# A change to a kernel

A Trainium2 kernel in raw Bass. Each change is traced through the code before it is run; then its result is given, and at the end why.

## The inputs

From the reference program:

~~~python
D_MODEL = 2048
BATCH = 1
SEQ = 256
DEPTH = 1
N_BRANCH = 4
BRANCH_W = D_MODEL // N_BRANCH
NSA_HEADS = 8
NSA_KV_GROUPS = 2
NSA_HEAD_DIM = BRANCH_W // NSA_HEADS
CMP_LEN = 32
CMP_STRIDE = 16
SLC_BLOCK = 64
SLC_TOP_N = 16
WIN = 512
Q_BLOCK = 128
S5_GROUP = 16
S5_GROUPS = BRANCH_W // S5_GROUP
S5_STATE = 64
POOL_WINDOWS = (2, 4, 8, 16)
POOL_GROUPS = len(POOL_WINDOWS)
POOL_GROUP = BRANCH_W // POOL_GROUPS
RET_HEADS = 4
RET_HEAD_DIM = BRANCH_W // RET_HEADS
RET_CHUNK = 128
D_FF = 4 * D_MODEL
PLE_DIM = 256
NORM_EPS = 1e-6
NEG_INF = -1e30
FORCE_BONUS = 1e4
NSA_Q_COLS = NSA_HEADS * NSA_HEAD_DIM
NSA_KV_COLS = 6 * NSA_KV_GROUPS * NSA_HEAD_DIM
NSA_GATE_COLS = 3 * NSA_HEADS
SPLIT_SIZES = (NSA_Q_COLS, NSA_KV_COLS, NSA_GATE_COLS, BRANCH_W, BRANCH_W,
               BRANCH_W, BRANCH_W, BRANCH_W, BRANCH_W, N_BRANCH * D_MODEL)
IN_COLS = sum(SPLIT_SIZES)
kernel_name = "hybrid_nsa_s5_pool_retention_block"
~~~

The reference program's inputs, by name, type and shape:

~~~text
x: float32 [1, 256, 2048]
p: float32 [1, 1, 256, 256]
g_mix: float32 [1, 2048]
w_in: float32 [1, 2048, 12568]
w_cmp_k: float32 [1, 32, 64, 64]
w_cmp_v: float32 [1, 32, 64, 64]
s5_a_re: float32 [1, 32, 64]
s5_a_im: float32 [1, 32, 64]
s5_log_dt: float32 [1, 32]
s5_b_re: float32 [1, 32, 64, 16]
s5_b_im: float32 [1, 32, 64, 16]
s5_c_re: float32 [1, 32, 16, 64]
s5_c_im: float32 [1, 32, 16, 64]
s5_d: float32 [1, 512]
s5_w_glu: float32 [1, 512, 1024]
pool_w: float32 [1, 4, 128, 128]
pool_scale: float32 [1, 512]
w_branch: float32 [1, 4, 512, 2048]
w_out: float32 [1, 2048, 2048]
g_mlp: float32 [1, 2048]
w_mlp_up: float32 [1, 2048, 8192]
w_mlp_down: float32 [1, 8192, 2048]
w_ple_gate: float32 [1, 2048, 2048]
w_ple_proj: float32 [1, 256, 2048]
g_final: float32 [2048]
~~~

## The kernel

This version passes the check below. Parts that the changes do not touch are left out, as marked.

~~~python
import math
from contextlib import ExitStack
import numpy as np
import concourse.bass as bass
from concourse import mybir
F32 = mybir.dt.float32
F32R = mybir.dt.float32r
ALU = mybir.AluOpType
ACT = mybir.ActivationFunctionType
AX_X = mybir.AxisListType.X
P = 128
D = 2048
S = 256
TT = S // P
KT = D // P
CW = 512
TK = 2
NCH = D // CW
TPU = KT // TK
BW = D // 4
NH, NG, DH = 8, 2, 64
R = NH // NG
NCMP = (S - 32) // 16 + 1
CP = 32
RH, RD = 4, 128
SG, SN, SC = 32, 64, 16
ST = SG * SN // P
TH = P
EPS = 1e-6
NEG = -1e30
# ... lines 31 to 39 stand in the diff
RK0 = RQ0 + BW
RV0 = RK0 + BW
RG0 = RV0 + BW
ZS = RG0 + BW
NZ = -(-ZS // CW)
ZLAST = ZS - (NZ - 1) * CW
U_MG = NZ
U_GP = U_MG + 4 * NCH
# ... lines 48 to 60 left out
TP_RET, TP_GLU, TP_M = 0, 1, 2
TP_H = TP_M + NCH
TP_FF = TP_H + NCH
TP_P = TP_FF + NFG * NCH
X_LOADS = [(0, TPU - 1), (1, 1)]
X_SQUARES = [(0, TPU - 1), (1, 2)]
X_SCALED = 4
RING = 4
# ... lines 69 to 75 stand in the diff
A_U5 = A_RS[-1] + 1
A_RQUAD = A_U5 + 2
A_S5 = [A_RQUAD + 2 + 7 * n + (11 if n >= 4 else 0) for n in range(8)]
A_END = 4 * NCH * TPU
def hybrid_layer(nc, a, out):
    ctx = ExitStack()
    with ctx:
        offset = [-(-nc.sbuf_base // 32) * 32]
        names = [0]
        def at(off, shape, dt=F32):
            names[0] += 1
            return nc.alloc_sbuf_tensor_at(f"sb{names[0]}", [P, *shape], dt, offset=off).ap()
        def size(shape):
            return 4 * int(np.prod(shape))
        class Region:
            def __init__(self, off, nbytes):
                self.off, self.end = off, off + nbytes
            def __call__(self, *shape, dt=F32):
                off, self.off = self.off, -(-(self.off + size(shape)) // 32) * 32
                assert self.off <= self.end, (self.off, self.end)
                return at(off, shape, dt)
# ... lines 97 to 100 left out
        KB = 1024
        always = Region(*region(54 * KB))
        ra = region(32 * KB)
        rb = region(32 * KB)
        rc = region(ZS * 2 * 4)
# ... lines 106 to 109 left out
        ident = always(P)
        g_mix = always(KT)
        g_mlp = always(KT)
# ... lines 113 to 120 left out
        u_hi, u_lo = r(KT, S, dt=F32R), r(KT, S, dt=F32R)
        r = Region(*ra)
        v_hi, v_lo = r(KT, S, dt=F32R), r(KT, S, dt=F32R)
        r = Region(*rb)
        o_hi, o_lo = r(KT, S, dt=F32R), r(KT, S, dt=F32R)
        r = Region(*rb)
        f_hi, f_lo = r(KT, S, dt=F32R), r(KT, S, dt=F32R)
        r = Region(*rc)
        z = r(TT, ZS)
        r = Region(*rc)
        m_hi, m_lo = r(KT, S, dt=F32R), r(KT, S, dt=F32R)
        r = Region(*rd)
        xin = r(TT, D)
        xt = r(KT, S)
# ... lines 135 to 142 left out
        w_cmp = m(32, P)
        kv_ct = m(NG, S)
        m = Region(rd[0], 8 * KB)
        rot = m(2, TT, P)
        rtmp = m(BW)
        m = Region(mix_at, mix_end - mix_at)
        band = m(4, 2, S)
        w_pool = m(4, P)
        pool_s = m(4)
# ... lines 152 to 163 stand in the diff
        cmask = m(2, TT, CP)
        tri = m(P)
        prob = m(2, 6 * P)
        prob_t = m(2, 6 * P)
        stat = m(NH, 16)
        cstat = m(4, TT, NH)
        m = Region(mix_at, mix_end - mix_at)
        decay = m(RH, 3 * P)
# ... lines 172 to 180 left out
        rot_c = [at(rb[0] + size((4, S)), [8, TH]), m(8, TH)]
        rot_s = [at(rb[0] + size((KT + 4, S)), [8, TH]), m(8, TH)]
# ... lines 183 to 185 left out
        top = (mix_end - size((2, 4, P))) // 32 * 32
        assert m.off <= top
        s5_b = [s5_b0, at(top, [2, 4, P])]
# ... lines 189 to 194 left out
        junk = at(rd[0], [D])
# ... lines 196 to 200 left out
        h = at(gates_off, [TT, D])
        pgate = at(rb[0], [4, TT * CW])
        g_fin = at(rc[0], [D])
        psum = [ctx.enter_context(nc.psum_tensor(f"ps{i}", [P, 2 * CW], F32)) for i in range(4)]
        acc = psum[:2]
        aux = psum[2:]
# ... lines 207 to 225 left out
        cmp_in = sem("cmp_in")
# ... lines 227 to 240 left out
        out_act = sem("out_act")
        out_sem = sem("out_stored")
        ssq_done = sem("ssq_done")
        var_done = sem("var_done")
        std_done = sem("std_done")
        rstd_done = sem("rstd_done")
        pt_hi = sem("pt_hi")
        pt_lo = sem("pt_lo")
# ... lines 249 to 255 stand in the diff
            "s5_dt s5_arg s5_exp s5_th s5_sin u5_tr u5_sb bu_done bu_used sh_done c_done y5_done y5_gelu y5_hi y5_lo "
            "glu_done sq_done merged_done").split()}
        C = CW
        def cols(w, r0, c0, width=C):
            rows = slice(r0, r0 + TK * P) if isinstance(r0, int) else bass.ds(r0, TK * P)
            cs = slice(c0, c0 + width) if isinstance(c0, int) else bass.ds(c0, width)
            return w[rows, cs].rearrange("(k p) n -> p k n", p=P)
        def load_tile(sp, u, j, src, width=C):
# ... lines 264 to 266 left out
            sp.dma_start(raw[:, s, :].rearrange("p (k n) -> p k n", k=TK)[:, :, 0:width], src)\
                .then_inc(raw_in[s], 16)
        def split_hi(act, u, j):
# ... lines 270 to 274 left out
            act.activation(whi[:, j % RING, :], raw[:, j % RING, :], ACT.Copy).then_inc(hi_done, 1)
# ... lines 276 to 281 left out
        def products(pe, u, j, g, par, x_hi, x_lo, kt, first, last, width=C):
            if first:
# ... lines 284 to 287 left out
            for k in range(TK):
                w_h = whi[:, s, k * C:k * C + width]
                w_l = wlo[:, s, k * C:k * C + width]
                for tt in range(TT):
                    o = acc[par][:, tt * C:tt * C + width]
                    xh = x_hi[:, kt + k, tt * P:(tt + 1) * P]
                    xl = x_lo[:, kt + k, tt * P:(tt + 1) * P]
                    pe.matmul(o, xh, w_h, start=first and k == 0, stop=False)
                    pe.matmul(o, xh, w_l, start=False, stop=False)
                    mm = pe.matmul(o, xl, w_h, start=False, stop=last and k == TK - 1)
            mm.then_inc(tile_used, 1)
        def group_ready(eng, u, j):
            eng.wait_ge(tile_used, u * TPU + (j + 1))
        def quad_in(pe, n, par, src):
            if not isinstance(n, int) or n >= 2:
                pe.wait_ge(tp_lo, n - 1)
            for k in range(4):
                for tt in range(TT):
                    mm = pe.transpose(aux[par][:, k * S + tt * P:k * S + (tt + 1) * P], src(k, tt), ident[:, :])
            mm.then_inc(tp_in, 1)
        def quad_hi(act, n, par, dst, scale=None):
            act.wait_ge(tp_in, n + 1)
            if scale is None:
                act.activation(dst.rearrange("p k t -> p (k t)"), aux[par][:, :], ACT.Copy).then_inc(tp_hi, 1)
                return
            for k in range(4):
                i = act.activation(dst[:, k, :], aux[par][:, k * S:(k + 1) * S], ACT.Copy, scale=scale[:, k:k + 1])
            i.then_inc(tp_hi, 1)
        def quad_lo(v, n, par, dst, hi, scale=None):
            v.wait_ge(tp_hi, n + 1)
            if scale is None:
# ... lines 319 to 321 left out
            for k in range(4):
                i = v.scalar_tensor_tensor(out=dst[:, k, :], in0=aux[par][:, k * S:(k + 1) * S],
                                           scalar=scale[:, k:k + 1], in1=hi[:, k, :].bitcast(F32),
# ... lines 325 to 330 left out
            def until(n):
                while at_tile[0] < min(n, A_END):
                    step(at_tile[0])
                    at_tile[0] += 1
# ... lines 335 to 338 left out
        def _(sp):
            sp.dma_start(g_mix[:, :], a["g_mix"]).then_inc(g_in, 16)
            for i in range(NZ):
# ... lines 342 to 350 left out
                if i == 1:
                    sp.dma_start(s5p[:, :, :], a["s5p"]).then_inc(const_in, 16)
                    sp.dma_start(ident[:, :], a["ident"]).then_inc(const_in, 16)
                    sp.dma_start(g_mlp[:, :], a["g_mlp"]).then_inc(const_in, 16)
                    sp.dma_start(s5_d[:, :], a["s5_d"]).then_inc(const_in, 16)
                    sp.dma_start(p_raw[:, :, :], a["pt"].rearrange("(k p) t -> p k t", p=P)).then_inc(p_in, 16)
                if i == 3:
# ... lines 358 to 363 stand in the diff
                if i == 5:
                    sp.dma_start(w_pool[:, :, :], a["w_pool"].rearrange("g c d -> c g d")).then_inc(pool_in, 16)
            def gate_tile(t):
                i, j = t // TPU, t % TPU
                load_tile(sp, U_MG + i, j, cols(a["w_in"], j * TK * P, ZS + (i % 4) * D + (i // 4) * C))
                if j == LOADED and i:
                    gate_store(i - 1)
# ... lines 371 to 374 left out
            until(A_QTR + LOADED)
            sp.wait_ge(sg["pool_lo"], 1)
            sp.wait_ge(sg["cmp_sum"], 1)
            sp.dma_start(cmask[:, :, :, :], a["cmask"]).then_inc(mask_in, 16)
            sp.dma_start(tri[:, :], a["tri"]).then_inc(mask_in, 16)
# ... lines 380 to 393 left out
            for j in range(TPU):
                if j < 4:
                    src = cols(a["w_glu"], (j % 2) * TK * P, (1 - j // 2) * C)
                else:
                    src = cols(a["w_pp"], 0, (j - 4) * C)
                load_tile(sp, U_GP, j, src)
# ... lines 400 to 439 left out
        def _(pe):
# ... lines 441 to 459 left out
            until(A_BAND)
# ... lines 461 to 463 left out
            for g in range(4):
                pe.matmul(aux[0][:, g * S:(g + 1) * S], z[:, 0, PL0 + g * P:PL0 + (g + 1) * P],
                          band[:, g, 0, :], start=True, stop=False)
                mm = pe.matmul(aux[0][:, g * S + P:(g + 1) * S], z[:, 1, PL0 + g * P:PL0 + (g + 1) * P],
                               band[:, g, 1, P:S], start=False, stop=True)
            mm.then_inc(sg["pool_band"], 1)
            for g in range(NG):
                for tt in range(TT):
                    mm = pe.transpose(aux[1][:, g * S + tt * P:g * S + (tt + 1) * P],
                                      z[:, tt, KV0 + g * P:KV0 + (g + 1) * P], ident[:, :])
            mm.then_inc(sg["cmp_tr"], 1)
            until(A_POOL)
            pe.wait_ge(sg["pool_copied"], 1)
# ... lines 477 to 531 stand in the diff
            for g in range(NG):
                for tt in range(TT):
                    o = (g * TT + tt) * P
                    mm = pe.transpose(aux[1][:, o:o + P], pc[:, tt, g * R:(g + 1) * R, :], ident[:, :])
            mm.then_inc(sg["pc_tr"], 1)
            for hd in range(NH):
                until(A_HEAD[hd] + 3)
                pe.wait_ge(sg["sc_scaled"], hd + 1)
                if hd == 0:
                    pe.wait_ge(sg["pc_sb"], 1)
                if hd >= 1:
                    pe.wait_ge(sg["pt_sb"], 2 * hd)
                blocks = [(i, b) for i in range(2) for b in range(3)]
# ... lines 545 to 572 stand in the diff
            for k in range(4):
                for tt in range(TT):
                    mm = pe.transpose(aux[0][:, k * S + tt * P:k * S + (tt + 1) * P],
                                      z[:, tt, RQ0 + k * P:RQ0 + (k + 1) * P], ident[:, :])
            mm.then_inc(sg["rq_tr"], 1)
            for k in range(4):
                for tt in range(TT):
                    mm = pe.transpose(aux[1][:, k * S + tt * P:k * S + (tt + 1) * P],
                                      z[:, tt, RK0 + k * P:RK0 + (k + 1) * P], ident[:, :])
            mm.then_inc(sg["rk_tr"], 1)
# ... lines 583 to 607 left out
            for k in range(4):
                for tt in range(TT):
                    mm = pe.transpose(aux[0][:, k * S + tt * P:k * S + (tt + 1) * P],
                                      z[:, tt, S50 + k * P:S50 + (k + 1) * P], ident[:, :])
            mm.then_inc(sg["u5_tr"], 1)
# ... lines 613 to 617 left out
            def s5_inputs(n):
# ... lines 619 to 623 left out
                for i in range(4):
                    for im in range(2):
                        o = im * C + i * P
                        mm = pe.matmul(aux[0][:, o:o + P], s5_b[q % 2][:, im, i, :], u5_t[:, q, hf * P:(hf + 1) * P],
                                       start=True, stop=True)
                mm.then_inc(sg["bu_done"], 1)
            def s5_outputs(n):
# ... lines 631 to 637 left out
                for i in range(4):
                    o = aux[1][32 * i:32 * i + 32, (q % 2) * C + hf * P:(q % 2) * C + (hf + 1) * P]
                    pe.matmul(o, s5_c[:, 0, 4 * q + i, :], vr[:, i, :], start=True, stop=False)
                    mm = pe.matmul(o, s5_c[:, 1, 4 * q + i, :], vi[:, i, :], start=False, stop=True)
                mm.then_inc(sg["c_done"], 1)
# ... lines 643 to 683 left out
            def mlp_group(g, first, final):
                for n in range(2 * NCH):
                    up = n < NCH
                    for j in range(TPU):
                        if first and n == 0 and j in (0, TPU - 2):
# ... lines 689 to 693 left out
                        if first and n == 0 and j == 3:
# ... lines 695 to 715 left out
        def _(act):
            act.wait_ge(zeros_done, 1)
            act.activation(rstd[:, 0, 0:1], z[:, 0, 0:1], ACT.Copy)
            act.wait_ge(g_in, 16)
            def x_high(j):
                act.wait_ge(xt_in[j], 16)
                for k in range(TK * j, TK * (j + 1)):
                    i = act.activation(u_hi[:, k, :], xt[:, k, :], ACT.Copy, scale=g_mix[:, k:k + 1])
                i.then_inc(x_hi, 1)
            def leave(i):
                group_ready(act, i, TPU - 1)
                width = C if i < NZ - 1 else ZLAST
                act.activation(z[:, 0, i * C:i * C + width], acc[i % 2][:, 0:width], ACT.Copy,
                               scale=rstd[:, 0, 0:1]).then_inc(grp_free, 1)
# ... lines 730 to 732 left out
            for i in range(NZ):
# ... lines 734 to 748 left out
                if i == 2:
                    act.wait_ge(const_in, 64)
                    act.activation(small[:, 0, :], s5p[:, 2, :], ACT.Exp).then_inc(sg["s5_dt"], 1)
                if i == 3:
                    act.wait_ge(sg["s5_arg"], 1)
                    act.activation(small[:, 2, :], small[:, 1, :], ACT.Exp).then_inc(sg["s5_exp"], 1)
# ... lines 755 to 758 left out
            def gate_tile(t):
                i, j = t // TPU, t % TPU
                split_hi(act, U_MG + i, j + AHEAD)
                if j == TPU - 1:
# ... lines 763 to 765 left out
                    for tt in range(TT):
                        act.activation(gstage[:, i % 2, tt * C:(tt + 1) * C],
                                       acc[(G_MG + i) % 2][:, tt * C:(tt + 1) * C],
                                       ACT.Sigmoid, scale=rstd[:, 0, tt:tt + 1]).then_inc(grp_free, 1)
            until = interleaved(gate_tile)
            until(A_BAND)
            act.wait_ge(sg["pool_band"], 1)
            act.activation(pool_t[:, :, :].rearrange("p g t -> p (g t)"), aux[0][:, :], ACT.Copy)\
                .then_inc(sg["pool_copied"], 1)
            until(A_POOL)
            act.wait_ge(sg["pool_mixed"], 1)
# ... lines 777 to 791 stand in the diff
            for hd in range(NH):
                until(A_HEAD[hd] + 1)
                act.wait_ge(sg["sc_max"], hd + 1)
# ... lines 795 to 811 stand in the diff
                    act.wait_ge(sg["nsa_lo"], hd // 4 + 1)
            until(A_RTR)
            act.wait_ge(sg["rq_tr"], 1)
            act.activation(rq_t[:, :, :].rearrange("p k t -> p (k t)"), aux[0][:, :], ACT.Copy).then_inc(sg["rq_sb"], 1)
            act.wait_ge(sg["rk_tr"], 1)
            act.activation(rk_t[:, :, :].rearrange("p k t -> p (k t)"), aux[1][:, :], ACT.Copy).then_inc(sg["rk_sb"], 1)
            until(A_RTR + 1)
            act.activation(rgate[:, :, :], z[:, :, RG0:RG0 + BW], ACT.Silu).then_inc(sg["rgate_done"], 1)
# ... lines 820 to 834 left out
            act.activation(u5_t[:, :, :].rearrange("p k t -> p (k t)"), aux[0][:, :], ACT.Copy).then_inc(sg["u5_sb"], 1)
            for q in range(4):
# ... lines 837 to 840 left out
                act.activation(y_hi[:, q, :], y5[:, :], ACT.Copy).then_inc(sg["y5_hi"], 1)
            act.wait_ge(p_in, 16)
            act.wait_ge(sg["bu_done"], 4 * TT)
            act.activation(p_hi[:, :, :], p_raw[:, :, :], ACT.Copy).then_inc(pt_hi, 1)
# ... lines 845 to 869 left out
            def mlp_group(g, first, final):
                for n in range(2 * NCH):
                    u = g * (2 * NCH) + (U_FF + n)
                    for j in range(TPU):
# ... lines 874 to 876 left out
                        if first and n == 0 and j == 4:
# ... lines 878 to 883 left out
                        if first and n == 0 and j == TPU - 1:
# ... lines 885 to 889 left out
                    if n < NCH:
                        group_ready(act, u, TPU - 1)
                        for tt in range(TT):
                            act.activation(relu[n % 2][:, tt * C:(tt + 1) * C],
                                           acc[(G_FF + n) % 2][:, tt * C:(tt + 1) * C], ACT.Relu,
                                           scale=rstd[:, 1, tt:tt + 1]).then_inc(grp_free, 1)
# ... lines 896 to 921 left out
            for n in range(NCH):
                hc = h[:, 1, n * C:(n + 1) * C]
                act.activation(hc, hc, ACT.Copy, scale=rstd[:, 2, 1:2]).then_inc(out_act, 1)
# ... lines 925 to 928 left out
        def _(v):
            done = [0]
            def link(ins):
                done[0] += 1
                ins.then_inc(dve, 1)
                v.wait_ge(dve, done[0])
            def mean_square(n):
                v.wait_ge(ssq_done, TT * (n + 1))
                v.tensor_scalar(ssq[:, n, :], ssq[:, n, :], 1.0 / D, EPS, ALU.mult, ALU.add).then_inc(var_done, 1)
# ... lines 938 to 941 left out
            def s5_angles():
# ... lines 943 to 946 left out
                link(v.tensor_scalar(sm(4), sm(3), 1.0 / (2 * math.pi), magic, ALU.mult, ALU.add))
                link(v.tensor_scalar(sm(4), sm(4), -magic, None, ALU.add))
# ... lines 949 to 951 left out
                src = 3
                for part in (p1, p2, p3):
                    link(v.scalar_tensor_tensor(out=sm(5), in0=sm(4), scalar=-part, in1=sm(src), op0=ALU.mult, op1=ALU.add))
                    src = 5
                top = float(np.nextafter(np.float32(math.pi), np.float32(0)))
# ... lines 957 to 959 left out
                v.tensor_scalar(sm(7), sm(7), -1.0, math.pi / 2, ALU.mult, ALU.add).then_inc(sg["s5_th"], 1)
            def s5_numerator():
# ... lines 962 to 964 left out
                link(v.tensor_scalar(sm(10), sm(10), -1.0, None, ALU.add))
# ... lines 966 to 968 left out
                link(v.tensor_tensor(sm(14), sm(12), sm(13), ALU.add))
                link(v.reciprocal(sm(14), sm(14)))
            def s5_coefficients():
                link(v.tensor_tensor(sm(12), sm(10), s5p[:, 0, :], ALU.mult))
                link(v.tensor_tensor(sm(13), sm(11), s5p[:, 1, :], ALU.mult))
                link(v.tensor_tensor(sm(12), sm(12), sm(13), ALU.add))
# ... lines 975 to 981 left out
            def s5_power(k):
                c0, s0, c1, s1 = (20 + 2 * k + i for i in range(4))
                link(v.tensor_tensor(sm(12), sm(c0), sm(c0), ALU.mult))
                link(v.tensor_tensor(sm(13), sm(s0), sm(s0), ALU.mult))
                link(v.tensor_tensor(sm(c1), sm(12), sm(13), ALU.subtract))
                link(v.tensor_tensor(sm(12), sm(c0), sm(s0), ALU.mult))
                link(v.tensor_scalar(sm(s1), sm(12), 2.0, None, ALU.mult))
            def s5_double(half, k, parts=("cos", "sin")):
                c, s_ = rot_c[half], rot_s[half]
                n = 2 ** k
                pw = lambda i: small[:, i, 8 * half:8 * half + 8].rearrange("p (i o) -> p i o", o=1)\
                    .to_broadcast([P, 8, n])
                ck, sk = pw(20 + 2 * k), pw(21 + 2 * k)
                a_, b_ = s5_tmp[:, 0, :, 0:n], s5_tmp[:, 1, :, 0:n]
                if half:
# ... lines 997 to 1004 left out
                if "sin" in parts:
                    link(v.tensor_tensor(a_, c[:, :, 0:n], sk, ALU.mult))
                    link(v.tensor_tensor(b_, s_[:, :, 0:n], ck, ALU.mult))
                    link(v.tensor_tensor(s_[:, :, n:2 * n], a_, b_, ALU.add))
# ... lines 1009 to 1039 left out
                        s5_double(0, j + 2)
                    if i == 7 and 3 <= j < 7:
                        s5_double(0, 5 + (j - 3) // 2, ("sin", "cos")[j % 2])
                if i:
                    leave(i)
                if i == 2:
                    s5_angles()
            def gate_tile(t):
# ... lines 1048 to 1053 stand in the diff
            v.wait_ge(sg["pool_hi"], 4)
            for g in range(4):
                i = v.scalar_tensor_tensor(out=o_lo[:, 8 + g, :], in0=aux[0][:, g * S:(g + 1) * S],
                                           scalar=pool_s[:, g:g + 1], in1=o_hi[:, 8 + g, :].bitcast(F32),
                                           op0=ALU.mult, op1=ALU.subtract)
# ... lines 1059 to 1087 stand in the diff
                                    cstat[:, 0, tt, :].rearrange("p (h o) -> p h o", o=1).to_broadcast([P, NH, CP]),
# ... lines 1089 to 1095 stand in the diff
            link(v.tensor_reduce(cstat[:, 1, :, :], pc[:, :, :, :], AX_X, ALU.add))
            link(v.tensor_scalar(cstat[:, 2, :, :], cstat[:, 1, :, :], 1e-30, None, ALU.max))
            link(v.reciprocal(cstat[:, 3, :, :], cstat[:, 2, :, :]))
            v.wait_ge(sg["ngate_done"], 1)
            link(v.tensor_tensor(cstat[:, 2, :, :], cstat[:, 3, :, :], ngate[:, :, 0:NH], ALU.mult))
            for tt in range(TT):
                i = v.tensor_tensor(pc[:, tt, :, :], pc[:, tt, :, :],
                                    cstat[:, 2, tt, :].rearrange("p (h o) -> p h o", o=1).to_broadcast([P, NH, CP]),
# ... lines 1104 to 1106 left out
            until(A_PCT)
            v.wait_ge(sg["pc_tr"], 1)
            v.tensor_copy(pc_t[:, :, :, :].rearrange("p g t q -> p (g t q)"), aux[1][:, 0:C]).then_inc(sg["pc_sb"], 1)
            def rotate(i):
                c0, tt = (RQ0, RK0)[i // 2], i % 2
                x = z[:, tt, c0:c0 + BW]
                heads = x.rearrange("p (h d) -> p h d", h=RH)
                sw = x.rearrange("p (h i two) -> p h i two", h=RH, two=2)[:, :, :, ::-1]
                cs = rot[:, 0, tt:tt + 1, :].to_broadcast([P, RH, P])
                sn = rot[:, 1, tt:tt + 1, :].to_broadcast([P, RH, P])
                link(v.tensor_tensor(rtmp[:, :].rearrange("p (h i two) -> p h i two", h=RH, two=2), sw,
                                     sn.rearrange("p h (i two) -> p h i two", two=2), ALU.mult))
                link(v.tensor_tensor(heads, heads, cs, ALU.mult))
                v.tensor_tensor(x, x, rtmp[:, :], ALU.add).then_inc(sg["rot_done"], 1)
# ... lines 1121 to 1131 stand in the diff
                v.wait_ge(sg["sc_exp"], 4 * hd + 4)
                link(v.reciprocal(stat[:, hd, 8:12], stat[:, hd, 4:8]))
                for n, tt in enumerate((1, 0)):
                    link(v.tensor_tensor(stat[:, hd, 12 + 2 * n:14 + 2 * n], stat[:, hd, 8 + 2 * n:10 + 2 * n],
                                         ngate[:, tt, NH + hd % 2 * R + hd // 2:3 * NH:NH], ALU.mult))
                for n, (o, w) in enumerate(((0, S), (S, S), (C, P), (C + P, P))):
                    i = v.tensor_scalar(prob[:, hd % 2, o:o + w], prob[:, hd % 2, o:o + w], stat[:, hd, 12 + n:13 + n],
                                        None, ALU.mult)
# ... lines 1140 to 1165 left out
            v.tensor_scalar(rstat[:, 0, :], rstat[:, 0, :], 1.0 / RD, EPS, ALU.mult, ALU.add).then_inc(sg["ry_var"], 1)
# ... lines 1167 to 1179 left out
            def s5_sum(q):
# ... lines 1181 to 1183 left out
                v.scalar_tensor_tensor(out=y5[:, :], in0=u5_t[:, q, :], scalar=s5_d[:, q:q + 1],
                                       in1=aux[1][:, (q % 2) * C:(q % 2) * C + S], op0=ALU.mult, op1=ALU.add)\
# ... lines 1186 to 1191 left out
            by_state = lambda i: sm(i).rearrange("p (i o) -> p i o", o=1).to_broadcast([P, ST, 32])
# ... lines 1193 to 1200 left out
            link(v.tensor_tensor(c_im, wide(sr), wide(si), ALU.add))
            A3 = lambda x: x[:, :, :]
            for n in range(4 * TT):
# ... lines 1204 to 1223 left out
                link(v.tensor_tensor(A3(vr), A3(t1), A3(t2), ALU.add))
# ... lines 1225 to 1232 left out
                for i in range(4):
                    r_ = small[:, 2, 4 * q + i:4 * q + i + 1].to_broadcast([P, TH])
                    for src, dst, st in ((vr, sr, 34), (vi, si, 35)):
                        init = 0.0 if hf == 0 else small[:, st, i:i + 1]
                        link(v.tensor_tensor_scan(dst[:, i, :], r_, src[:, i, :], init, ALU.mult, ALU.add))
# ... lines 1238 to 1251 left out
                if hf == 0:
                    hr, hi_ = vr[:, :, TH - 1], vi[:, :, TH - 1]
                    c1, s1 = small[:, 20, 4 * q:4 * q + 4], small[:, 21, 4 * q:4 * q + 4]
                    a_, b_ = small[:, 36, 0:4], small[:, 37, 0:4]
                    link(v.tensor_tensor(a_, hr, c1, ALU.mult))
                    link(v.tensor_tensor(b_, hi_, s1, ALU.mult))
                    link(v.tensor_tensor(small[:, 34, 0:4], a_, b_, ALU.add))
                    link(v.tensor_tensor(a_, hr, s1, ALU.mult))
# ... lines 1260 to 1292 left out
            for n in range(NCH):
                for j in range(TPU):
                    split_lo(v, U_BR + n, j + AHEAD)
                    if j % 2 == 1:
# ... lines 1297 to 1306 left out
                        else:
# ... lines 1308 to 1310 left out
                            link(v.tensor_tensor(merged[:, :], merged[:, :], prodt[:, :], ALU.add))
# ... lines 1312 to 1314 left out
            def add_residual(n, par):
                hc = h[:, :, n * C:(n + 1) * C]
                v.tensor_tensor(hc, acc[par][:, :].rearrange("p (t n) -> p t n", t=TT), hc, ALU.add)\
# ... lines 1318 to 1329 left out
            def mlp_group(g, first, final):
                for n in range(2 * NCH):
                    u = g * (2 * NCH) + (U_FF + n)
                    for j in range(TPU):
# ... lines 1334 to 1337 left out
                        if first and n == 0 and j == 4:
                            hidden_lo(NCH - 1)
                        if first and n == 0 and j == TPU - 1:
# ... lines 1341 to 1360 left out
            for n in range(NCH):
# ... lines 1362 to 1369 left out
                for tt in range(TT):
# ... lines 1371 to 1374 left out
                    v.tensor_tensor(hc, hc, ga, ALU.add).then_inc(h_done, 1)
            v.wait_ge(last_ssq, TT * NCH)
            link(v.tensor_reduce(ssq[:, 2, :], ssq_last[:, :, :], AX_X, ALU.add))
            v.tensor_scalar(ssq[:, 2, :], ssq[:, 2, :], 1.0 / D, EPS, ALU.mult, ALU.add).then_inc(var_done, 1)
# ... lines 1379 to 1385 left out
def band_matrix():
    t = np.arange(S)
    out = np.zeros((S, 4, S), np.float32)
# ... lines 1389 to 1391 left out
    return np.ascontiguousarray(out.reshape(TT, P, 4, S).transpose(1, 2, 0, 3))
def rotation():
    angle = np.repeat(1.0 / 10000.0 ** np.linspace(0.0, 1.0, RD // 2), 2)
    angle = np.arange(S)[:, None] * angle[None, :]
    sign = np.where(np.arange(RD) % 2 == 0, -1.0, 1.0)
    both = np.stack([np.cos(angle), np.sin(angle) * sign]).reshape(2, TT, P, RD)
    return np.ascontiguousarray(both.transpose(2, 0, 1, 3).astype(np.float32))
def decays():
    gamma = 1.0 - 2.0 ** (-5.0 - np.arange(RH))
    rel = np.arange(S)[None, :] - np.arange(P)[:, None]
    d = np.where(rel >= 0, gamma[:, None, None] ** np.maximum(rel, 0), 0.0) * RD ** -0.5
    d = np.concatenate([d, d[:, :, :P]], axis=2)
    return np.ascontiguousarray(d.transpose(1, 0, 2).astype(np.float32))
def compressed_mask():
    t, n = np.arange(S)[:, None], np.arange(CP)[None, :]
# ... lines 1407 to 1412 stand in the diff
    import concourse.bacc as bacc
    from concourse.bass_utils import run_bass_kernel_spmd
    f32 = np.float32
    x, p = np.asarray(x), np.asarray(p)
    def by_partition(v):
        return np.ascontiguousarray(np.asarray(v).reshape(-1, P).T)
    def states(v):
        return np.asarray(v)[0].reshape(ST, P).T
    w_cmp = np.zeros((P, 32, P), f32)
    w_cmp[:DH, :, :DH] = np.asarray(w_cmp_k)[0].transpose(1, 0, 2)
    w_cmp[DH:, :, DH:] = np.asarray(w_cmp_v)[0].transpose(1, 0, 2)
    s5_b = np.zeros((4, 4, 2, SC, 2, 4, 2, SN), f32)
    s5_c = np.zeros((2, SN, 2, ST, 2, SC), f32)
    for im, (b, c) in enumerate(((s5_b_re, s5_c_re), (s5_b_im, s5_c_im))):
        b = np.asarray(b)[0].reshape(4, 4, 2, SN, SC)
        c = np.asarray(c)[0].reshape(ST, 2, SC, SN)
        for j in range(2):
            for i in range(4):
                s5_b[:, i, j, :, im, i, j, :] = b[:, i, j].transpose(0, 2, 1)
            s5_c[j, :, im, :, j, :] = c[:, j].transpose(2, 0, 1)
# ... lines 1433 to 1440 stand in the diff
    arrays = {
        "x": x[0], "xt": x[0].T, "pt": p[0, 0].T,
        "g_mix": by_partition(g_mix), "g_mlp": by_partition(g_mlp),
        "g_final": np.broadcast_to(np.asarray(g_final)[None, :], (P, D)),
        "w_in": w_in, "w_mix": w_in[:, order], "w_glu": np.asarray(s5_w_glu)[0], "w_pp": np.asarray(w_ple_proj)[0],
        "w_branch": w_branch, "w_out": np.asarray(w_out)[0],
        "w_up": np.asarray(w_mlp_up)[0], "w_down": np.asarray(w_mlp_down)[0], "w_pg": np.asarray(w_ple_gate)[0],
        "w_pool": np.asarray(pool_w)[0], "pool_scale": by_partition(pool_scale), "w_cmp": w_cmp,
# ... lines 1449 to 1455 stand in the diff
    aps = {k[3:]: nc.dram_tensor(k, v.shape, mybir.dt.from_np(v.dtype), kind="ExternalInput").ap()
           for k, v in arrays.items()}
    out = nc.dram_tensor("out", (S, D), F32, kind="ExternalOutput").ap()
    hybrid_layer(nc, aps, out)
    r = run_bass_kernel_spmd(nc, [arrays], core_ids=[0])
    return r.results[0]["out"].reshape(1, S, D)
~~~

## The check

Each version is built for the chip and then run in the instruction-level simulator with its race detector on. The run must end, and the outputs must be finite and agree with the reference within bounds. A version can fail by a data race, a semaphore race, a deadlock, NaN or inf, wrong values, a read of memory that it has not written, or a refusal by the build. The simulator fills memory that was never written with NaN and refuses most reads of bytes that still belong to an earlier tile.

## Change 1, to the kernel above

~~~diff
--- before.py
+++ after.py
@@ -31,9 +31,9 @@
 FF = 4 * D
 NFG = FF // D
 PD = 256
-Q0 = 0
-KV0 = Q0 + NH * DH
-NG0 = KV0 + 6 * NG * DH
+KV0 = 0
+Q0 = KV0 + 6 * NG * DH
+NG0 = Q0 + NH * DH
 S50 = NG0 + 3 * NH
 PL0 = S50 + BW
 RQ0 = PL0 + BW
@@ -69,7 +69,7 @@
 AHEAD = RING - 1
 WARM = 4
 LOADED = 7
-A_BAND, A_POOL, A_QTR, A_KTR, A_CS, A_PCT = 2, 4, 7, 8, 9, 13
+A_BAND, A_POOL, A_SEL, A_QTR, A_KTR, A_CS, A_PCT = 2, 4, 6, 7, 8, 9, 13
 A_HEAD = [14 + 4 * i for i in range(NH)]
 A_RTR = A_HEAD[-1] + 5
 A_RS = [A_RTR + 2 + i for i in range(RH)]
@@ -152,12 +152,13 @@
         pool_t = m(4, S)
         s5_tmp = m(2, 8, TH // 2)
         m = Region(mix_at, mix_end - mix_at)
-        q_t = m(4, S)
-        k_t = m(2, S)
-        kvc = m(NG, R, CP)
-        xg = m(NG, P)
-        xk = m(P)
-        kc_t = m(CP)
+        q_t = m(NH + 1, S)
+        k_t = m(NG, S)
+        o_tail = size((12, S))
+        cmp_sel = at(rb[0] + o_tail, [2 * NG, P])
+        cmp_part = at(rb[0] + o_tail + size((2 * NG, P)), [2, 3 * DH])
+        xg = at(rb[0] + size((KT, S)) + o_tail, [NH, DH])
+        kc_t = at(rb[0] + size((KT, S)) + o_tail + size((NH, DH)), [NG, CP])
         pc = m(TT, NH, CP)
         pc_t = m(NG, TT, P)
         ngate = m(TT, 3 * NH)
@@ -249,7 +250,7 @@
         dve = sem("dve_step")
         sg = {n: sem(n) for n in (
             "pool_band pool_copied pool_mixed pool_hi pool_lo "
-            "cmp_tr cmp_copied cmp_sum cmp_sb xg_tr xg_sb kc_tr kc_sb q_tr q_sb k_tr k_sb "
+            "cmp_tr cmp_copied cmp_sum cmp_sb xg_zero xg_sum xg_sb q_tr q_sb k_tr k_sb "
             "ngate_done cs_done cs_sub cs_exp pc_done pc_tr pc_sb "
             "sc_done sc_max sc_exp sc_scaled pt_tr pt_sb pv_done nsa_hi nsa_lo "
             "rot_done rq_tr rq_sb rk_tr rk_sb rs_done rs_dec ry_done ry_ssq ry_var ry_std rgate_done ret_done "
@@ -358,6 +359,7 @@
                     sp.wait_ge(x_lo, TPU)
                     sp.wait_ge(ssq_done, TT)
                     sp.dma_start(w_cmp[:, :, :], a["w_cmp"]).then_inc(cmp_in, 16)
+                    sp.dma_start(cmp_sel[:, :, :], a["cmp_sel"]).then_inc(cmp_in, 16)
                     sp.dma_start(pool_s[:, :], a["pool_scale"]).then_inc(pool_in, 16)
                 if i == 4:
                     sp.dma_start(band[:, :, :, :], a["band"]).then_inc(pool_in, 16)
@@ -477,55 +479,74 @@
             for g in range(4):
                 mm = pe.matmul(aux[0][:, g * S:(g + 1) * S], w_pool[:, g, :], pool_t[:, g, :], start=True, stop=True)
             mm.then_inc(sg["pool_mixed"], 1)
-            pe.wait_ge(cmp_in, 16)
+            pe.wait_ge(cmp_in, 32)
             pe.wait_ge(sg["cmp_copied"], 1)
-            o = aux[1][:, C:C + NG * NCMP].rearrange("p (g n) -> p g n", g=NG)
-            for l in range(32):
-                mm = pe.matmul(o, w_cmp[:, l, :], kv_ct[:, :, l:l + 16 * (NCMP - 1) + 1:16],
-                               start=l == 0, stop=l == 31)
+            for b0 in range(0, 16, 4):
+                for i in range(4):
+                    mm = pe.matmul(aux[1][32 * i:32 * i + 32, C:C + 2 * P], kv_ct[:, :, b0 + i:S:16],
+                                   w_cmp[:, b0 + i:32:16, :], start=b0 == 0, stop=b0 == 12)
             mm.then_inc(sg["cmp_sum"], 1)
+            until(A_SEL)
+            pe.wait_ge(sg["cmp_sb"], 1)
+            for g in range(NG):
+                for i in range(2):
+                    pe.matmul(aux[1][:, g * DH:(g + 1) * DH], cmp_sel[:, 2 * g + i, :], cmp_part[:, i, P:P + DH],
+                              start=i == 0, stop=i == 1)
+            for g in range(NG):
+                for i in range(2):
+                    mm = pe.matmul(aux[1][:, P + g * CP:P + (g + 1) * CP], cmp_part[:, i, 0:P],
+                                   cmp_sel[:, 2 * g + i, 0:CP], start=i == 0, stop=i == 1)
+            mm.then_inc(sg["xg_sum"], 1)
+            def q_pairs(c0, o):
+                for tt in range(TT):
+                    mm = pe.transpose(o[:, tt * P:(tt + 1) * P], z[:, tt, c0:c0 + P], ident[:, :])
+                return mm
+            def q_block(hd, half):
+                return hd // 2 if half == hd % 2 else NH // 2 + (hd + 1) // 2
             until(A_QTR)
             pe.wait_ge(sg["pool_lo"], 1)
             for k in range(4):
-                for tt in range(TT):
-                    mm = pe.transpose(aux[0][:, k * S + tt * P:k * S + (tt + 1) * P],
-                                      z[:, tt, Q0 + k * P:Q0 + (k + 1) * P], ident[:, :])
+                mm = q_pairs(Q0 + k * P, aux[0][:, k * S:(k + 1) * S])
             mm.then_inc(sg["q_tr"], 1)
-            pe.wait_ge(sg["cmp_sb"], 1)
-            for g in range(NG):
-                mm = pe.transpose(aux[1][:, g * P:(g + 1) * P], kvc[:, g, :, :], ident[:, :])
-            mm.then_inc(sg["xg_tr"], 1)
             until(A_KTR)
-            pe.wait_ge(sg["xg_sb"], 1)
-            pe.transpose(aux[1][:, C:C + CP], xk[0:CP, :], ident[0:CP, 0:CP]).then_inc(sg["kc_tr"], 1)
-            pe.wait_ge(sg["q_sb"], 1)
-            for i in range(2):
-                c0 = KV0 + (2 + 2 * i) * P
-                for tt in range(TT):
-                    o = i * S + tt * P
-                    mm = pe.transpose(aux[0][:, o:o + P], z[:, tt, c0:c0 + P], ident[:, :])
-            mm.then_inc(sg["k_tr"], 1)
-            until(A_CS)
-            pe.wait_ge(sg["kc_sb"], 1)
             for g in range(NG):
                 for tt in range(TT):
-                    for rr in range(R):
-                        o = g * C + (tt * R + rr) * CP
-                        mm = pe.matmul(aux[1][:, o:o + CP], q_t[g * DH:(g + 1) * DH, rr, tt * P:(tt + 1) * P],
-                                       kc_t[g * DH:(g + 1) * DH, :], start=True, stop=True)
-            mm.then_inc(sg["cs_done"], 1)
-            pe.wait_ge(sg["k_sb"], 1)
+                    o = C + g * S + tt * P
+                    mm = pe.transpose(aux[1][:, o:o + P], z[:, tt, KV0 + (2 + g) * P:KV0 + (3 + g) * P], ident[:, :])
+            mm.then_inc(sg["k_tr"], 1)
+            q_pairs(Q0 + 4 * P - DH, aux[1][:, S:2 * S])
+            pe.wait_ge(sg["q_sb"], 1)
+            for k in range(4):
+                mm = q_pairs(Q0 + k * P - DH, aux[0][:, k * S:(k + 1) * S])
+            mm.then_inc(sg["q_tr"], 1)
+            def cmp_scores(rr):
+                for g in range(NG):
+                    for tt in range(TT):
+                        o = tt * C + (g * R + rr) * CP
+                        mm = pe.matmul(aux[1][:, o:o + CP],
+                                       q_t[tt * DH:(tt + 1) * DH, q_block(2 * rr + g, tt), tt * P:(tt + 1) * P],
+                                       kc_t[tt * DH:(tt + 1) * DH, g, :], start=True, stop=True)
+                return mm
             def scores(hd):
-                lo = DH * (hd % 2)
                 if hd >= 1:
                     pe.wait_ge(sg["sc_exp"], 4 * hd)
                 for tt in (1, 0):
+                    n = (tt + 1) * P
                     for i in range(2):
-                        n = (tt + 1) * P
-                        o = (0 if tt else C) + i * n
-                        mm = pe.matmul(aux[0][:, o:o + n], q_t[lo:lo + DH, hd // 2, tt * P:(tt + 1) * P],
-                                       k_t[lo:lo + DH, i, 0:n], start=True, stop=True)
+                        o = i * C + (0 if tt else S)
+                        mm = pe.matmul(aux[0][:, o:o + n],
+                                       q_t[i * DH:(i + 1) * DH, q_block(hd, i), tt * P:(tt + 1) * P],
+                                       k_t[i * DH:(i + 1) * DH, hd % 2, 0:n], start=True, stop=True)
                 mm.then_inc(sg["sc_done"], 1)
+            until(A_CS)
+            pe.wait_ge(sg["xg_sb"], 1)
+            pe.wait_ge(sg["k_sb"], 1)
+            pe.wait_ge(sg["q_sb"], 2)
+            cmp_scores(0)
+            cmp_scores(1)
+            until(A_CS + 1)
+            cmp_scores(2)
+            cmp_scores(3).then_inc(sg["cs_done"], 1)
             scores(0)
             until(A_PCT)
             pe.wait_ge(sg["pc_done"], 1)
@@ -545,28 +566,29 @@
                 for n, (i, b) in enumerate(blocks):
                     src = prob[:, hd % 2, :]
                     s0 = 4 * P + i * P if b == 0 else i * 2 * P + (b - 1) * P
-                    o = aux[1][:, n * P:(n + 1) * P] if n < 4 else aux[0][:, C + 2 * P + (n - 4) * P:C + 2 * P + (n - 3) * P]
+                    o = aux[1][:, n * P:(n + 1) * P] if n < 4 else aux[0][:, (n - 4) * C + 3 * P:(n - 3) * C]
                     mm = pe.transpose(o, src[:, s0:s0 + P], ident[:, :])
                 mm.then_inc(sg["pt_tr"], 1)
                 until(A_HEAD[hd] + 4)
                 pe.wait_ge(sg["pt_sb"], 2 * hd + 2)
                 if hd + 1 < NH:
                     scores(hd + 1)
-                lo = DH * (hd % 2)
-                g = hd % 2
-                if hd == 4:
+                if hd % 2 == 0:
+                    continue
+                rr = hd // 2
+                if rr == 2:
                     pe.wait_ge(sg["nsa_lo"], 1)
-                o = aux[1][lo:lo + DH, C + (hd // 2 % 2) * S:C + (hd // 2 % 2 + 1) * S]
-                first = True
+                o = [aux[1][g * DH:(g + 1) * DH, C + rr % 2 * S:C + (rr % 2 + 1) * S] for g in range(NG)]
                 for i in range(2):
-                    v0 = KV0 + (3 + 2 * i) * P + g * DH
                     for kt in range(2):
-                        b = prob_t[:, hd % 2, (3 * i + 2 * kt) * P:(3 * i + 2 + kt) * P]
-                        pe.matmul(o[:, kt * P:S], z[:, kt, v0:v0 + DH], b, start=first, stop=False)
-                        first = False
-                rr = hd // 2
-                pe.matmul(o, xg[rr * CP:(rr + 1) * CP, g, DH:P], pc_t[rr * CP:(rr + 1) * CP, g, :, :],
-                          start=False, stop=True).then_inc(sg["pv_done"], 1)
+                        for g in range(NG):
+                            v0 = KV0 + (4 + i) * P + g * DH
+                            pe.matmul(o[g][:, kt * P:S], z[:, kt, v0:v0 + DH],
+                                      prob_t[:, g, (3 * i + 2 * kt) * P:(3 * i + 2 + kt) * P],
+                                      start=i == 0 and kt == 0, stop=False)
+                for g in range(NG):
+                    mm = pe.matmul(o[g], xg[:, 2 * rr + g, :], pc_t[:, g, :, :], start=False, stop=True)
+                mm.then_inc(sg["pv_done"], 1)
             until(A_RTR)
             pe.wait_ge(sg["nsa_lo"], 2)
             pe.wait_ge(sg["rot_done"], 4)
@@ -777,15 +799,20 @@
             for g in range(4):
                 act.activation(o_hi[:, 8 + g, :], aux[0][:, g * S:(g + 1) * S], ACT.Copy, scale=pool_s[:, g:g + 1])\
                     .then_inc(sg["pool_hi"], 1)
+            def q_heads(half):
+                act.wait_ge(sg["q_tr"], half + 1)
+                if half:
+                    act.activation(q_t[:, NH, :], aux[1][:, S:2 * S], ACT.Copy, scale=DH ** -0.5)
+                act.activation(q_t[:, 4 * half:4 * half + 4, :].rearrange("p k t -> p (k t)"), aux[0][:, :], ACT.Copy,
+                               scale=DH ** -0.5).then_inc(sg["q_sb"], 1)
             until(A_QTR)
-            act.wait_ge(sg["q_tr"], 1)
-            act.activation(q_t[:, :, :].rearrange("p k t -> p (k t)"), aux[0][:, :], ACT.Copy, scale=DH ** -0.5)\
-                .then_inc(sg["q_sb"], 1)
+            q_heads(0)
             until(A_KTR)
             act.wait_ge(sg["k_tr"], 1)
-            act.activation(k_t[:, :, :].rearrange("p k t -> p (k t)"), aux[0][:, 0:2 * S], ACT.Copy).then_inc(sg["k_sb"], 1)
+            act.activation(k_t[:, :, :].rearrange("p k t -> p (k t)"), aux[1][:, C:2 * C], ACT.Copy).then_inc(sg["k_sb"], 1)
+            q_heads(1)
             act.activation(ngate[:, :, :], z[:, :, NG0:NG0 + 3 * NH], ACT.Sigmoid).then_inc(sg["ngate_done"], 1)
-            until(A_CS + 2)
+            until(A_CS + 3)
             act.wait_ge(sg["cs_sub"], 1)
             act.activation(pc[:, :, :, :].rearrange("p t h n -> p (t h n)"),
                            pc[:, :, :, :].rearrange("p t h n -> p (t h n)"), ACT.Exp).then_inc(sg["cs_exp"], 1)
@@ -795,17 +822,20 @@
                 if hd >= 2:
                     act.wait_ge(sg["pt_tr"], hd - 1)
                 for n, (o, w) in enumerate(((0, S), (S, S), (C, P), (C + P, P))):
-                    act.activation(prob[:, hd % 2, o:o + w], aux[0][:, o:o + w], ACT.Exp, bias=stat[:, hd, n:n + 1],
+                    src = n % 2 * C + n // 2 * S
+                    act.activation(prob[:, hd % 2, o:o + w], aux[0][:, src:src + w], ACT.Exp, bias=stat[:, hd, n:n + 1],
                                    accum_out=stat[:, hd, 4 + n:5 + n]).then_inc(sg["sc_exp"], 1)
                 until(A_HEAD[hd] + 3)
                 act.wait_ge(sg["pt_tr"], hd + 1)
                 if hd >= 2:
-                    act.wait_ge(sg["pv_done"], hd - 1)
+                    act.wait_ge(sg["pv_done"], hd // 2)
                 act.activation(prob_t[:, hd % 2, 0:C], aux[1][:, 0:C], ACT.Copy).then_inc(sg["pt_sb"], 1)
-                act.activation(prob_t[:, hd % 2, C:6 * P], aux[0][:, C + S:2 * C], ACT.Copy).then_inc(sg["pt_sb"], 1)
+                act.activation(prob_t[:, hd % 2, C:6 * P].rearrange("p (i k) -> p i k", i=2),
+                               aux[0][:, :].rearrange("p (i k) -> p i k", i=2)[:, :, 3 * P:4 * P], ACT.Copy)\
+                    .then_inc(sg["pt_sb"], 1)
                 if hd % 4 == 3:
                     until(A_HEAD[hd] + 4)
-                    act.wait_ge(sg["pv_done"], hd + 1)
+                    act.wait_ge(sg["pv_done"], hd // 2 + 1)
                     k = hd // 4 * 2
                     act.activation(o_hi[:, k:k + 2, :].rearrange("p k t -> p (k t)"), aux[1][:, C:2 * C], ACT.Copy)\
                         .then_inc(sg["nsa_hi"], 1)
@@ -1048,6 +1078,7 @@
                 split_lo(v, U_MG + t // TPU, t % TPU + AHEAD)
             until = interleaved(gate_tile)
             until(A_BAND)
+            v.memset(xg[:, :, :], 0.0).then_inc(sg["xg_zero"], 1)
             v.wait_ge(sg["cmp_tr"], 1)
             v.tensor_copy(kv_ct[:, :, :].rearrange("p g t -> p (g t)"), aux[1][:, 0:NG * S]).then_inc(sg["cmp_copied"], 1)
             until(A_POOL)
@@ -1059,29 +1090,27 @@
             i.then_inc(sg["pool_lo"], 1)
             v.wait_ge(sg["cmp_sum"], 1)
             v.wait_ge(sg["pool_lo"], 1)
-            link(v.memset(kvc[:, :, :, :], 0.0))
-            for g in range(NG):
-                src = aux[1][:, C + g * NCMP:C + (g + 1) * NCMP].rearrange("p (o n) -> p o n", o=1)
-                i = v.tensor_copy(kvc[:, g, :, 0:NCMP], src.to_broadcast([P, R, NCMP]))
-            i.then_inc(sg["cmp_sb"], 1)
-            until(A_QTR)
-            v.wait_ge(sg["xg_tr"], 1)
-            v.tensor_copy(xg[:, :, :].rearrange("p g e -> p (g e)"), aux[1][:, 0:NG * P])
-            v.tensor_copy(xk[0:CP, :].rearrange("p (g e) -> p g e", g=NG),
-                          aux[1][0:CP, 0:NG * P].rearrange("p (g e) -> p g e", g=NG)[:, :, 0:DH]).then_inc(sg["xg_sb"], 1)
-            until(A_KTR)
-            v.wait_ge(sg["kc_tr"], 1)
-            v.tensor_copy(kc_t[:, :], aux[1][:, C:C + CP]).then_inc(sg["kc_sb"], 1)
-            until(A_CS)
+            for i in range(2):
+                k = aux[1][:, C + i * P:C + i * P + DH].rearrange("p (o e) -> p o e", o=1)
+                v.tensor_copy(cmp_part[:, i, 0:P].rearrange("p (o e) -> p o e", o=2), k.to_broadcast([P, 2, DH]))
+            v.tensor_copy(cmp_part[:, :, P:P + DH],
+                          aux[1][:, C:C + 2 * P].rearrange("p (a e) -> p a e", a=2)[:, :, DH:P]).then_inc(sg["cmp_sb"], 1)
+            until(A_SEL)
+            v.wait_ge(sg["xg_sum"], 1)
+            v.wait_ge(sg["xg_zero"], 1)
+            for rr in range(R):
+                rows = slice(rr * CP, (rr + 1) * CP)
+                v.tensor_copy(xg[rows, 2 * rr:2 * rr + 2, :].rearrange("p g e -> p (g e)"), aux[1][rows, 0:NG * DH])
+            v.tensor_copy(kc_t[:, :, :].rearrange("p g n -> p (g n)"), aux[1][:, P:P + NG * CP]).then_inc(sg["xg_sb"], 1)
+            until(A_CS + 1)
             v.wait_ge(sg["cs_done"], 1)
             v.wait_ge(mask_in, 32)
-            sc = aux[1][:, :].rearrange("p (g x) -> p g x", g=NG)[:, :, 0:TT * R * CP]\
-                .rearrange("p g (t r n) -> p t g r n", t=TT, r=R)
+            sc = aux[1][:, :].rearrange("p (t x) -> p t x", t=TT)[:, :, 0:NH * CP]\
+                .rearrange("p t (h n) -> p t h n", h=NH)
             def bc_mask(which, tt):
                 return cmask[:, which, tt:tt + 1, :].to_broadcast([P, NH, CP])
             for tt in range(TT):
-                link(v.tensor_tensor(pc[:, tt, :, :].rearrange("p (g r) n -> p g r n", g=NG), sc[:, tt, :, :, :],
-                                     bc_mask(0, tt).rearrange("p (g r) n -> p g r n", g=NG), ALU.add))
+                link(v.tensor_tensor(pc[:, tt, :, :], sc[:, tt, :, :], bc_mask(0, tt), ALU.add))
             link(v.tensor_reduce(cstat[:, 0, :, :], pc[:, :, :, :], AX_X, ALU.max))
             for tt in range(TT):
                 i = v.tensor_tensor(pc[:, tt, :, :], pc[:, tt, :, :],
@@ -1089,7 +1118,7 @@
                                     ALU.subtract)
                 link(i)
             v.sem_inc(sg["cs_sub"], 1)
-            until(A_CS + 2)
+            until(A_CS + 3)
             v.wait_ge(sg["cs_exp"], 1)
             for tt in range(TT):
                 link(v.tensor_tensor(pc[:, tt, :, :], pc[:, tt, :, :], bc_mask(1, tt), ALU.mult))
@@ -1121,11 +1150,12 @@
             for hd in range(NH):
                 until(A_HEAD[hd])
                 v.wait_ge(sg["sc_done"], hd + 1)
-                s1 = aux[0][:, 0:C].rearrange("p (i k) -> p i k", i=2)
-                s0 = aux[0][:, C:C + S].rearrange("p (i k) -> p i k", i=2)
-                tri2 = tri[:, :].rearrange("p (o k) -> p o k", o=1).to_broadcast([P, 2, P])
-                link(v.tensor_tensor(s1[:, :, P:S], s1[:, :, P:S], tri2, ALU.add))
-                link(v.tensor_tensor(s0, s0, tri2, ALU.add))
+                both = aux[0][:, :].rearrange("p (i k) -> p i k", i=2)
+                s1, s0 = both[:, :, 0:S], both[:, :, S:S + P]
+                for i in range(2):
+                    edge = both[:, i, P:3 * P].rearrange("p (b k) -> p b k", b=2)
+                    link(v.tensor_tensor(edge, edge, tri[:, :].rearrange("p (o k) -> p o k", o=1).to_broadcast([P, 2, P]),
+                                         ALU.add))
                 v.tensor_reduce(stat[:, hd, 0:2], s1, AX_X, ALU.max, negate=True)
                 v.tensor_reduce(stat[:, hd, 2:4], s0, AX_X, ALU.max, negate=True).then_inc(sg["sc_max"], 1)
                 until(A_HEAD[hd] + 1)
@@ -1407,6 +1437,13 @@
     seen = (n < NCMP) & (16 * n + 31 <= t)
     both = np.stack([np.where(seen, 0.0, NEG), seen.astype(np.float64)]).reshape(2, TT, P, CP)
     return np.ascontiguousarray(both.transpose(2, 0, 1, 3).astype(np.float32))
+def block_sums():
+    sel = np.zeros((4, NG, 16, NG, 2, R, CP), np.float32)
+    for g in range(NG):
+        for half in range(2):
+            for n in range(NCMP):
+                sel[:, g, n + half, g, half, :, n] = 1.0
+    return np.ascontiguousarray(sel.reshape(P, 2 * NG, P))
 def kernel(x, p, g_mix, w_in, w_cmp_k, w_cmp_v, s5_a_re, s5_a_im, s5_log_dt, s5_b_re, s5_b_im,
            s5_c_re, s5_c_im, s5_d, s5_w_glu, pool_w, pool_scale, w_branch, w_out, g_mlp,
            w_mlp_up, w_mlp_down, w_ple_gate, w_ple_proj, g_final):
@@ -1433,8 +1470,9 @@
     dt = np.broadcast_to(np.asarray(s5_log_dt)[0][:, None], (SG, SN)).reshape(ST, P).T
     causal = np.arange(P)[None, :] <= np.arange(P)[:, None]
     head_order = np.arange(NH * DH).reshape(NG, R, DH).transpose(1, 0, 2).ravel()
-    pair_order = np.arange(2 * NG * DH).reshape(2, NG, DH).transpose(1, 0, 2).ravel()
-    order = np.concatenate([Q0 + head_order, KV0 + pair_order, np.arange(KV0 + 2 * P, ZS)])
+    kinds = NH * DH + np.arange(6 * NG * DH).reshape(6, NG, DH)
+    order = np.concatenate([kinds[[0, 1]].transpose(1, 0, 2).ravel(), kinds[[2, 4]].transpose(1, 0, 2).ravel(),
+                            kinds[3].ravel(), kinds[5].ravel(), head_order, np.arange(NG0, ZS)])
     w_in = np.asarray(w_in)[0]
     w_branch = np.asarray(w_branch)[0].reshape(D, D)
     w_branch = np.concatenate([w_branch[head_order], w_branch[BW:]])
@@ -1449,7 +1487,7 @@
         "s5p": np.stack([states(s5_a_re), states(s5_a_im), dt], axis=1),
         "s5_b": s5_b.reshape(4, P, 2, 4, P), "s5_c": s5_c.reshape(P, 2, ST, 32), "s5_d": by_partition(s5_d),
         "ident": np.eye(P, dtype=f32), "band": band_matrix(), "rot": rotation(), "decay": decays(),
-        "cmask": compressed_mask(), "tri": np.where(causal, 0.0, NEG).astype(f32),
+        "cmask": compressed_mask(), "cmp_sel": block_sums(), "tri": np.where(causal, 0.0, NEG).astype(f32),
     }
     arrays = {f"in_{k}": np.ascontiguousarray(v) for k, v in arrays.items()}
     nc = bacc.Bacc("TRN2", target_bir_lowering=False, num_devices=1)
~~~

### Trace

1. Hunks in order.
   - KV0=0, Q0=768, NG0 still 1280; A_SEL=6 is new.
   - Buffers: `q_t` has 9 blocks; `kvc` and `xk` go; `cmp_sel`, `cmp_part`, `xg`, `kc_t` move to the tails of `o_hi`/`o_lo` in rb.
   - Semaphores: `xg_zero`, `xg_sum` replace `xg_tr`, `kc_tr`, `kc_sb`. SP loads `cmp_sel` on `cmp_in`.
   - PE: compression in four column tiles, selection matmuls, shifted q transposes, scores split by half, P·V per head pair.
   - ACT: `q_heads`, new score sources, new `pv_done` counts. DVE: `xg` memset, `cmp_part`, `xg`, edge masks.
   - Host: `block_sums`, a new `order`.

2. Is the column order right? `kinds[[0, 1]]` transposed gives (k,v) of compression per group at blocks 0 and 1; `kinds[[2, 4]]` gives (k_slc,k_win) at blocks 2+g; `kinds[3]` and `kinds[5]` give the values at blocks 4 and 5. The readers use `KV0 + (2 + g) * P` and `KV0 + (4 + i) * P + g * DH`. They agree, and q follows at 768 in (rr,g) order.

3. Compression: for i=0, b0=0, `kv_ct[:, :, 0:S:16]` is [128,2,16], so 32 output rows; `w_cmp[:, 0:32:16, :]` streams 256 columns. The trips b0=0,4,8,12 cover taps 0..15 and 16..31 for i=0..3. Outputs start at partitions 0,32,64,96, distinct quadrants, so each `start=b0 == 0` clears only its own bits. Row 32i+16g+blk meets `sel[:, g, n + half, g, half, :, n]`; n+half ends at 15. The sum over i and half is the 32-tap window with stride 16.

4. Do the selected operands land right? V: `cmp_sel` gives 128 rows (r,n) by 64 columns at g*64. K: the doubled `cmp_part[:, i, 0:P]` gives both halves, 32 columns at 128+32g. All sit in bank 0 of `aux[1]`, each group closed before the next start. PE first waits for `cmp_copied` and `cmp_sb`. DVE fills `xg[rows, 2rr:2rr+2]` over its memset, so the K=128 product with `pc_t[:, g]` keeps only head rr's rows.

5. Do the new tail buffers fit? cmp_sel 2048 + cmp_part 1536 = 3584 of 4096 bytes; xg 2048 + kc_t 256 in the other tail. The printed rb users before then are `rot_c[0]` and `rot_s[0]`, blocks 4 to 7; pool writes 8 to 11. The definition of `s5_b0` is left out. `cmp_in` reaches 32 only after both loads, and PE waits for 32.

6. The mix region: q_t is 9216 bytes and k_t ends at 11264, over band, w_pool, pool_s and part of pool_t. Their last reader is `pool_lo`, on which PE waits before any q transpose. cmask and tri now lie over `s5_tmp`, used by DVE earlier in its program than `pool_lo`, for which SP waits. The growth is 2432 bytes; `mix_end` is left out.

7. `q_block`: hd=0 half 1 gives block 4, the transpose at Q0-64, heads (-1,0). hd=3 half 0 gives block 6, heads (3,4). hd=7 half 0 gives block 8, heads (7,8). Block 8 comes from `aux[1][:, S:2S]`. The neighbours read, KV and gate/S5 columns, are written parts of z. `q_tr` and `q_sb` reach 1 and 2, and the second fill of aux[0] waits for `q_sb` 1.

8. Does the fifth q block collide in bank 0 of aux[1]? PE writes columns 256..511 after `until(A_KTR)`. DVE's `xg` and `kc_t` copies read columns 0..191 of that bank, and PE waits for `xg_sb` only at `until(A_CS)`. Tile 7 needs the low split made in DVE step 4, which precedes those copies, so it orders nothing. No printed wait closes the bank.
   The bytes are disjoint, so data cannot be lost by overlap. The Trainium skill's PSUM page makes same-bank, same-quadrant access an error when simultaneous. After `xg_sum` DVE has five short copies; its step 5 split needs only tile 4 consumed, so it is ready. PE must first run tile 6 (12 matmuls of 512 columns), 8 transposes, tile 7 and 4 more transposes. Simultaneous access is thus improbable, though unordered; a bank-granular ordering check would reject it.

9. Compressed scores: tt selects the row half and also the bank (`o = tt * C + ...`), so two row tiles never share a bank. Columns reach 255, matching DVE's `0:NH * CP`. Waits `xg_sb` 1, `k_sb` 1, `q_sb` 2 precede the first write. `cs_done` comes after `A_CS + 1`, where DVE stands too; low splits reach tile 12, so PE's tile 9 is supplied. ACT's move to `A_CS + 3` needs tile 10 freed for slot 14, which PE frees after scores(0).

10. Head scores: half i writes bank i, columns 0..255 (tt=1) and 256..383 (tt=0). The edge 128..383 is exactly the two diagonal blocks. Exp sources for n=0..3 are 0, 512, 256, 768, with widths 256,256,128,128. Transposes 4 and 5 use columns 384..511 of each bank, read through `3 * P:4 * P`. scores(hd+1) waits for `pt_sb` 2hd+2, and `sc_scaled` orders the transposes after the exps.

11. P·V at hd=1: prob_t[0] and [1] are both full (`pt_sb` 4). Outputs are partitions 0..63 and 64..127, separate quadrants, so interleaved groups keep their bits. `pv_done` runs 1..4. ACT at hd=2 and 3 needs 1, at 6 and 7 needs 3; PE makes 1 at hd=1 and 3 at hd=5, before either is asked. Evacuation asks for 2 at hd=3 and 4 at hd=7. rr=2 waits for `nsa_lo` 1. No cycle appears.

12. Values, counts and shapes agree throughout. The riskiest access is the fifth q block in aux[1] bank 0 next to DVE's reads: no wait closes it, only disjoint columns `S:2 * S` against `0:192` and distance in time. The forecast leans to a pass, with a race report as the chief alternative.

Verdict before the run: it passes the check (chance of passing: 64 in 100).

### Result

The version failed with a data race.

~~~text
PsumBankConflict: PSUM bank conflict (core 0): PE WRITE(ps3) and the earlier DVE READ(ps3) both use PSUM bank 6, partitions 0-31, and nothing orders them: the earlier instruction is DVE instruction #224 and engine PE is only synchronized with DVE instructions through #218.
Prior Instruction I-11490 : DVE TensorCopy out=[dt.float32@sb47_95_set:[[64, 128], [1, 64]]] in=[dt.float32@ps3_set+128:[[1024, 128], [1, 64]]]  update:S[xg_sb]++1
Current Instruction I-2532 :  PE Matmult out=[dt.float32@ps3_set+256:[[1024, 128], [1, 128]]] in=[dt.float32@sb4_52_set:[[128, 128], [1, 128]], dt.float32@sb22_70_set+1216:[[8752, 128], [1, 128]]] start_tensor_calc=True stop_tensor_calc=True is_transpose=True tile_size=(128, 128) tile_position=(0, 0) 
~~~

## Trying a fix

Step 8 found it: DVE #224 is the `kc_t` copy from `ps3` column 128; the PE transpose writes column 256 of bank 6 from z column 1216, `Q0 + 4 * P - DH`. PE needs `xg_sb` before that call, rather than at `until(A_CS)`.

~~~diff
--- before.py
+++ after.py
@@ -515,4 +515,5 @@
                     mm = pe.transpose(aux[1][:, o:o + P], z[:, tt, KV0 + (2 + g) * P:KV0 + (3 + g) * P], ident[:, :])
             mm.then_inc(sg["k_tr"], 1)
+            pe.wait_ge(sg["xg_sb"], 1)
             q_pairs(Q0 + 4 * P - DH, aux[1][:, S:2 * S])
             pe.wait_ge(sg["q_sb"], 1)
@@ -540,5 +541,4 @@
                 mm.then_inc(sg["sc_done"], 1)
             until(A_CS)
-            pe.wait_ge(sg["xg_sb"], 1)
             pe.wait_ge(sg["k_sb"], 1)
             pe.wait_ge(sg["q_sb"], 2)
~~~

The moved wait puts all five DVE copies before the fifth block's write, and still precedes the compressed scores that read `kc_t`. DVE reaches `xg_sb` using only `xg_sum` and tiles that PE consumed earlier, so no cycle forms. Counts and space stay as they were. The other printed bank hand-overs have waits; the remaining risk is a later hidden fault, chiefly around the tails of rb, where `s5_b0` is left out. Chance of passing: 84 in 100.

The patched version passed the check.

The run confirms that the moved wait closes the conflict and that no second fault shows; the patched version was not run on a chip. It cures the fault and keeps the change, giving up any overlap of the fifth block and later PE work with the copies. "using only `xg_sum` and tiles that PE consumed earlier" is false: DVE also passes its own `xg_zero`, and its step 5 splits tile 8, not yet consumed by PE. The run ended, so the conclusion that no cycle forms still holds.

## Why change 1 failed

Order is owed by bank and quadrant, not by column: the message applies that rule, and the PSUM page of the Trainium skill states it. Before the change, PE passed `xg_sb` right after `until(A_KTR)`, ahead of its next write to `aux[1]`; the change moved that wait behind a new write.

On a chip, harm needs the two accesses to coincide. The skill then gives `PSUM_COLLISION` and wrong reads, even at disjoint columns. Whether they would coincide was not run.

The trace in hindsight. Step 8 found the exact pair and wrote "No printed wait closes the bank", even adding that a bank-granular check would reject it. Yet step 8 called simultaneous access "improbable", and step 12 counted "distance in time" and leaned to a pass. The check runs a race detector, so a missing order decides whatever the timing.

Step 8's "The bytes are disjoint, so data cannot be lost by overlap" is misleading: as told above, engines that collide at disjoint columns of a bank also give wrong reads. Its timing was also unproved. It called DVE's step 5 split "ready" because a slot was free, but that split makes the low part of tile 8, which also needs tile 8 loaded. PE's tile 7 does not need tile 8, so no printed wait holds PE's write back until DVE has passed step 5 and the copies. The printed position of `pe.wait_ge(sg["xg_sb"], 1)`, after `until(A_CS)`, was enough to forecast the race report.

To carry over. When a change gives one engine a new access, read or write, to a PSUM bank and quadrant that another engine also accesses, find the waits that order the two, directly or through other engines. If none do, neither disjoint columns nor an estimate of elapsed time closes it.
